# A change to a kernel

A Trainium2 kernel in raw Bass. Each change is traced through the code before it is run; then its result is given, and at the end why.

## The inputs

From the reference program:

~~~python
D_MODEL = 1024
BATCH = 1
SEQ = 256
DEPTH = 1
DEC_BATCH = 1
DEC_SEQ = 1024
PAST_LEN = 512
GRID_W = 64
A_HEAD_DIM = 64
A_WIDTH = D_MODEL // 2
A_HEADS = A_WIDTH // A_HEAD_DIM
A_DECAY_RANK = 64
A_ICLR_RANK = 64
A_GATE_RANK = 128
B_HEAD_DIM = 128
B_WIDTH = D_MODEL // 2
B_HEADS = B_WIDTH // B_HEAD_DIM
B_CHUNK = 64
CONV_K = 3
N_GROUPS = 4
EXPERTS_PER_GROUP = 4
N_EXPERTS = N_GROUPS * EXPERTS_PER_GROUP
EXPERT_TOP_K = 2
D_EXPERT = D_MODEL // 4
IN_SPLITS = (A_WIDTH, A_WIDTH + B_WIDTH, A_WIDTH + 2 * B_WIDTH, A_WIDTH + 2 * B_WIDTH + D_MODEL)
IN_COLS = A_WIDTH + 2 * B_WIDTH + 2 * D_MODEL
NORM_EPS = 1e-6
RWKV_GN_EPS = 64e-5
MLSTM_GN_EPS = 1e-5
kernel_name = 'bidir_rwkv7_mlstm_hmoe_diffusion_step'
~~~

The reference program's inputs, by name, type and shape:

~~~text
x_prompt: float32 [1, 256, 1024]
x_sample: float32 [1, 1024, 1024]
c: float32 [1, 1024]
c_ctx: float32 [1024]
state_rwkv: float32 [1, 1, 2, 8, 64, 64]
state_mlstm_C: float32 [1, 1, 2, 4, 128, 128]
state_mlstm_n: float32 [1, 1, 2, 4, 128]
state_mlstm_m: float32 [1, 1, 2, 4]
w_mod: float32 [1, 1024, 6144]
b_mod: float32 [1, 6144]
norm1_g: float32 [1, 1024]
norm2_g: float32 [1, 1024]
w_in: float32 [1, 1024, 3584]
rwkv_mu: float32 [1, 6, 512]
rwkv_w_r: float32 [1, 512, 512]
rwkv_w_k: float32 [1, 512, 512]
rwkv_w_v: float32 [1, 512, 512]
rwkv_w0: float32 [1, 2, 512]
rwkv_w1: float32 [1, 2, 512, 64]
rwkv_w2: float32 [1, 2, 64, 512]
rwkv_a0: float32 [1, 2, 512]
rwkv_a1: float32 [1, 2, 512, 64]
rwkv_a2: float32 [1, 2, 64, 512]
rwkv_g1: float32 [1, 512, 128]
rwkv_g2: float32 [1, 128, 512]
rwkv_k_k: float32 [1, 512]
rwkv_k_a: float32 [1, 512]
rwkv_r_k: float32 [1, 8, 64]
rwkv_ln_g: float32 [1, 512]
rwkv_ln_b: float32 [1, 512]
rwkv_w_proj: float32 [1, 512, 1024]
mlstm_conv: float32 [1, 3, 3, 512]
mlstm_w_q: float32 [1, 4, 128, 128]
mlstm_w_k: float32 [1, 4, 128, 128]
mlstm_w_v: float32 [1, 4, 128, 128]
mlstm_w_i: float32 [1, 2, 512, 4]
mlstm_b_i: float32 [1, 2, 4]
mlstm_w_f: float32 [1, 2, 512, 4]
mlstm_b_f: float32 [1, 2, 4]
mlstm_ln_g: float32 [1, 512]
mlstm_w_proj: float32 [1, 512, 1024]
w_out: float32 [1, 1024, 1024]
moe_w_group: float32 [1, 1024, 4]
moe_b_group: float32 [1, 4]
moe_w_expert: float32 [1, 1024, 16]
moe_b_expert: float32 [1, 16]
moe_w1: float32 [1, 16, 1024, 256]
moe_w3: float32 [1, 16, 1024, 256]
moe_w2: float32 [1, 16, 256, 1024]
final_norm_g: float32 [1024]
~~~

## The kernel

This version passes the check below. Parts that the changes do not touch are left out, as marked.

~~~python
from contextlib import ExitStack
import concourse.bass as bass
from concourse import mybir
F32 = mybir.dt.float32
ACT = mybir.ActivationFunctionType
ALU = mybir.AluOpType
AX = mybir.AxisListType
P = 128
D = 1024
KD = D // P
PROMPT, SAMPLE = 256, 1024
NT = PROMPT + SAMPLE
# ... lines 13 to 28 left out
    def __init__(self, engine, sem, start=0):
        self.engine, self.sem, self.n = engine, sem, start
# ... lines 31 to 36 left out
def semaphores(nc, ctx, prefix=""):
# ... lines 38 to 42 left out
    def sem(name):
        mine.append(nc.alloc_semaphore(prefix + name))
        return mine[-1]
# ... lines 46 to 54 left out
    def sb(name, shape):
        return ctx.enter_context(nc.sbuf_tensor(name, shape, F32))
    c.vec = sb("vec", [P, NVEC])
    c.ident = sb("ident", [P, P])
# ... lines 59 to 81 left out
def phase_ab(c):
    nc, io = c.nc, c.io
    with ExitStack() as ctx:
        sem = semaphores(nc, ctx)
        w = c.w_first
        def shared(early, late, early_shape, late_shape):
            with nc.sbuf_tensor(early, early_shape, F32) as first:
# ... lines 89 to 123 left out
        turned, act_evac, dve_evac = sem("a_turned"), sem("a_act_evac"), sem("a_dve_evac")
# ... lines 125 to 159 left out
        def _(pe):
            def turn(n):
                b, k = divmod(n, KD)
                first, width = BLOCKS[b]
                if k == 0:
                    tiles = (first + width) // P
                    pe.wait_ge(dve_scaled, (tiles + 1) // 2)
                    pe.wait_ge(act_scaled, tiles // 2)
                if n >= TURN_RING:
                    pe.wait_ge(act_evac if n % 2 == 0 else dve_evac, (n - TURN_RING) // 2 + 1)
                for i in range(width // P):
                    mm = pe.transpose(turn_space(n)[:, i * P:(i + 1) * P], x[:, first // P + i, k * P:(k + 1) * P], c.ident[:, :])
                mm.then_inc(turned, 1)
# ... lines 173 to 384 left out
        def _(act):
# ... lines 386 to 418 left out
            for n in range(0, TURNS, 2):
                b, k = divmod(n, KD)
                first, width = BLOCKS[b]
                act.wait_ge(turned, n + 1)
                act.activation(c.y[:, k, first:first + width], turn_space(n)[:, 0:width], ACT.Copy).then_inc(act_evac, 1)
# ... lines 424 to 426 left out
            for half in range(2):
                act.wait_ge(mod_half, 2 * half + 2)
                for k in range(half * HALF, half * HALF + HALF):
                    for cols, gain, shift in streams(k):
                        act.activation(rounded(h_hi[:, k, cols]), c.y[:, k, cols], ACT.Identity, bias=shift, scale=gain).then_inc(h_hi_set, 1)
# ... lines 432 to 468 left out
CH = 128
NCH = NT // CH
BH = 4
# ... lines 472 to 485 left out
def phase_c_prepare(c):
    nc, io = c.nc, c.io
    with ExitStack() as ctx:
        def sb(name, shape):
            return ctx.enter_context(nc.sbuf_tensor(name, shape, F32))
        sem = semaphores(nc, ctx)
# ... lines 492 to 499 left out
        pt = ctx.enter_context(nc.psum_tensor("c_pt", [P, 2, BH, P], F32))
# ... lines 501 to 640 left out
        def _(act):
# ... lines 642 to 657 left out
            for n in range(NCH):
                act.wait_ge(tok_ready, n + 1)
                act.activation(c.ktok[:, n], pt[:, n % 2], ACT.Copy, scale=P ** -0.5).then_inc(tok_read, 1)
            for n in range(NCH, 2 * NCH):
                if n == NCH + 6:
                    act.wait_ge(gate_dve, GATE_STEPS)
                    act.activation(c.rows[:, 1], c.rows[:, 1], ACT.Exp).then_inc(inter_set, 1)
                    act.activation(c.rows[:, 2], c.rows[:, 3], ACT.Exp, scale=-1.0).then_inc(inter_set, 1)
                act.wait_ge(tok_ready, n + 1)
                act.activation(c.vtok[:, n - NCH, :, 0:P], pt[:, n % 2], ACT.Copy).then_inc(tok_read, 1)
def phase_c_scan(c, order):
    nc, io = c.nc, c.io
    before, seen, first_of, last_of = [], {}, {}, {}
    for j, (s, d, ch) in enumerate(order):
        before.append(seen.get((s, d)))
        seen[(s, d)] = j
# ... lines 674 to 681 left out
    with ExitStack() as ctx:
        def sb(name, shape):
            return ctx.enter_context(nc.sbuf_tensor(name, shape, F32))
        def pb(name, shape):
            return ctx.enter_context(nc.psum_tensor(name, shape, F32))
        sem = semaphores(nc, ctx)
# ... lines 688 to 695 left out
        gate = sb("s_gate", [P, BH, NT])
# ... lines 697 to 705 left out
        norm_act, norm_pool, turned = sem("s_norm_act"), sem("s_norm_pool"), sem("s_turned")
# ... lines 707 to 714 left out
        def _(pe):
# ... lines 716 to 745 left out
            for n, ch in enumerate(done_order):
# ... lines 747 to 751 left out
                mm.then_inc(turned, 1)
        @block.vector
        def _(dve):
# ... lines 755 to 802 left out
            for n, ch in enumerate(done_order):
                dve.wait_ge(turned, n + 1)
                cols = slice(ch * CH, (ch + 1) * CH)
                dve.tensor_tensor(yb[:, :, cols], gate[:, :, cols], turn_bank(n), ALU.mult).then_inc(y_done, 1)
        @block.scalar
        def _(act):
            def first_y(j):
                s, d, ch = order[j]
                act.wait_ge(rden_set, j + 1)
                for h in range(BH):
                    act.activation(ytok[:, ch, h], p_nu[:, j % 2, h, 0:P], ACT.Copy, scale=rden[:, j % 2, h:h + 1]).then_inc(y1_set, 1)
            for j, (s, d, ch) in enumerate(order):
                end = (CH - 1) * (1 - d)
# ... lines 816 to 824 left out
                for h in range(BH):
                    act.wait_ge(exp_set, 4 * j + h + 1)
                    act.activation(kw[:, j % 2, h], c.ktok[:, ch, h], ACT.Copy, scale=expo[:, j % 2, h, end:end + 1]).then_inc(kw_set, 1)
# ... lines 828 to 833 left out
            for n, ch in enumerate(done_order):
                if LANES[n] == "A":
                    for h in range(BH):
                        act.activation(ytok[:, ch, h], ytok[:, ch, h], ACT.Identity, bias=shift[:, ch, h:h + 1],
                                       scale=inv[:, ch, h:h + 1]).then_inc(norm_act, 1)
        @block.gpsimd
        def _(pool):
            pool.memset(eps[:, :], 1e-5).then_inc(gate_set, 1)
            for j, (s, d, ch) in enumerate(order):
                end = (CH - 1) * (1 - d)
# ... lines 844 to 853 left out
                pool.tensor_copy(decay[:, j % 4], c.bc[:, r, 1, :, end]).then_inc(masked_decay, 1)
# ... lines 855 to 870 left out
        def _(sp):
            sp.dma_start(gate[:, :, :], c.sig[0:4].rearrange("h p t -> p h t")).then_inc(gate_in, 16)
# ... lines 873 to 886 left out
        def sb(name, shape):
            return ctx.enter_context(nc.sbuf_tensor(name, shape, F32))
        sem = semaphores(nc, ctx)
# ... lines 890 to 906 left out
RC = 64
# ... lines 908 to 910 left out
def phase_d_project(c):
# ... lines 912 to 914 left out
    RING, WSLOTS = 8, 4
# ... lines 916 to 925 left out
    at = {item: n for n, item in enumerate(work)}
# ... lines 927 to 934 left out
    after = {}
# ... lines 936 to 942 left out
    with ExitStack() as ctx:
        def sb(name, shape):
            return ctx.enter_context(nc.sbuf_tensor(name, shape, F32))
        sem = semaphores(nc, ctx)
# ... lines 947 to 957 left out
        loaded, gate_in, sq_set, summed, root_set, inv_set, turned, rows_set = (sem(f"d_{n}") for n in (
# ... lines 959 to 1011 left out
        def _(dve):
# ... lines 1013 to 1043 left out
            def split_mix(q):
                dve.wait_ge(mix_hi_set, q + 1)
                dve.tensor_tensor(rounded(mix_lo[:, q % RING]), mix[:, q % 2], mix_hi[:, q % RING], ALU.subtract).then_inc(mix_split, 1)
# ... lines 1047 to 1078 left out
            for n in range(len(work)):
# ... lines 1080 to 1087 left out
                if n == invert_after:
# ... lines 1089 to 1092 left out
                    dve.wait_ge(turned, 1)
                    dve.tensor_copy(inv_rows[:, :, :], p_rows[0:2 * TILES, :].rearrange("r (f t) -> r f t", f=4)).then_inc(rows_set, 1)
        @block.tensor
        def _(pe):
# ... lines 1097 to 1102 left out
            for n, item in enumerate(work):
# ... lines 1104 to 1157 left out
                if n == at[("tokens", "v", 4, 1)]:
# ... lines 1159 to 1161 left out
                    mm.then_inc(turned, 1)
        @block.scalar
        def _(act):
            def w_high(ci):
# ... lines 1166 to 1170 left out
                act.activation(rounded(w_hi[:, ci % WSLOTS]), w[:, ci % 2], ACT.Copy).then_inc(w_hi_set, 1)
            def mix_high(q):
                act.wait_ge(mixed, q + 1)
                act.wait_ge(mix_own, q + 1)
                if q >= RING:
                    act.wait_ge(used, (q - RING) // 4 + 1)
                act.activation(rounded(mix_hi[:, q % RING]), mix[:, q % 2], ACT.Copy).then_inc(mix_hi_set, 1)
            def keep_part(k):
# ... lines 1179 to 1181 left out
                for s, (first, width) in enumerate(STREAMS):
                    x = xa_col(first)
                    act.activation(mix[:, k % 2, first:first + width], c.xa[:, k, x:x + width], ACT.Copy, scale=keep_w[:, k:k + 1]).then_inc(kept_set, 1)
# ... lines 1185 to 1195 left out
            for n, item in enumerate(work):
# ... lines 1197 to 1225 left out
                if kind == "proj" and item[1] == "k":
# ... lines 1227 to 1231 left out
                    act.activation(hid[:, f % 2], stage[:, stores.index(n) % 2], ACT.Square, scale=c.vec[:, at_:at_ + 1]).then_inc(sq_set, 1)
# ... lines 1233 to 1241 left out
        def _(pool):
            pool.memset(c.mask_w[:, :, 0, :], 1.0).then_inc(zero, 1)
            pool.memset(c.mask_w[:, :, 1, :], -1.0).then_inc(zero, 1)
            pool.memset(c.mask_g[:, :, :, :], 1.0).then_inc(zero, 1)
# ... lines 1246 to 1264 left out
PIECE = 256
PIECES = NT // PIECE
UNITS = 2 * PIECES
class Operands:
    def __init__(self, c, ctx, sem, p, tag, alone=False):
        nc = c.nc
        self.c, self.p = c, p
        self.ar, self.kb, self.pend, self.bonus = c.ar[p % 2], c.kb[p % 2], c.pend[p % 2], c.bonus[p % 3]
        def sb(name, shape):
            return ctx.enter_context(nc.sbuf_tensor(f"{tag}{name}", shape, F32))
# ... lines 1275 to 1277 left out
        if alone:
            self.eneg, self.epos = (ctx.enter_context(nc.psum_tensor(f"{tag}{n}", [P, 2, 512], F32))[:, :, 0:PIECE] for n in ("eneg", "epos"))
        else:
            self.eneg, self.epos = sb("eneg", [P, 2, PIECE]), sb("epos", [P, 2, PIECE])
        self.kd, self.kna, self.kn, self.kds = sb("kd", [P, 2, PIECE]), sb("kna", [P, 2, PIECE]), sb("kn", [P, PIECE]), sb("kds", [P, PIECE])
        self.src = sb("src", [P, PIECE])
        self.rkn_in, self.sa_in = [sem(f"u_rkn_in{i}") for i in range(self.slots_b)], [sem(f"u_sa_in{i}") for i in range(self.slots_k)]
        (self.cum_set, self.edge_set, self.eneg_set, self.epos_set, self.kd_part, self.kd_set, self.kna_set, self.kn_set,
         self.a_set, self.r_set, self.b_set, self.k_set, self.kds_set, self.src_set, self.pend_set, self.bonus_ready, self.bonus_set,
         self.v_in) = (sem("u_" + n) for n in (
            "cum_set", "edge_set", "eneg_set", "epos_set", "kd_part", "kd_set", "kna_set", "kn_set", "a_set", "r_set", "b_set",
            "k_set", "kds_set", "src_set", "pend_set", "bonus_ready", "bonus_set", "v_in"))
    def vec(self, name):
        at = VEC[name] + self.p
        return self.c.vec[:, at:at + 1]
    def load(self, sp, k):
        b, d = divmod(k, 2)
        cols = slice(PIECE * b, PIECE * b + PIECE)
# ... lines 1296 to 1306 left out
    def load_v(self, sp):
        for e in range(2):
            at = self.p * P + 64 * e
            sp.dma_start(self.c.vt[self.p % 2][64 * e:64 * e + 64], self.c.v_rows[:, at:at + 64].rearrange("(n t) v -> t n v", t=RC)).then_inc(self.v_in, 16)
# ... lines 1311 to 1314 left out
    def sums(self, dve, k):
        step = slice(None, None, 1 - 2 * (k % 2))
# ... lines 1317 to 1322 left out
    def chunked(self, t):
        return t.rearrange("p (n t) -> p n t", t=RC)
    def out(self, t, k, x):
        b, d = divmod(k, 2)
        return t[:, d, 4 * b:4 * b + 4, x, :]
    def exps(self, act, k):
        act.wait_ge(self.cum_set, k + 1)
        if k >= 2:
# ... lines 1331 to 1333 left out
            act.wait_ge(self.k_set, k - 1)
            act.wait_ge(self.b_set, k - 1)
        act.activation(self.eneg[:, k % 2], self.cum[:, k % 2], ACT.Exp, scale=-DECAY_C).then_inc(self.eneg_set, 1)
        act.activation(self.epos[:, k % 2], self.cum[:, k % 2], ACT.Exp, scale=DECAY_C).then_inc(self.epos_set, 1)
    def key_part(self, act, k):
        self.wait_sa(act, k)
        if k >= 2:
            act.wait_ge(self.k_set, k - 1)
            act.wait_ge(self.kds_set, k // 2)
        act.activation(self.kd[:, k % 2], self.sa[:, k % self.slots_k, 1], ACT.Identity, bias=self.c.one_less_ka[:, self.p:self.p + 1],
                       scale=self.vec("rwkv_k_a")).then_inc(self.kd_part, 1)
    def edge(self, engine, k):
        b, d = divmod(k, 2)
        at = 0 if d == 0 else RC - 1
        engine.wait_ge(self.kn_set, b + 1)
        engine.tensor_copy(self.out(self.ar, k, 0)[:, :, at], self.chunked(self.kn[:, :])[:, :, at]).then_inc(self.edge_set, 1)
    def keys(self, pool, k):
# ... lines 1351 to 1359 left out
        kd, a = self.kd[:, k % 2], self.sa[:, k % self.slots_k, 1]
        pool.wait_ge(self.kn_set, b + 1)
        if k >= 2:
            pool.wait_ge(self.b_set, k - 1)
        pool.tensor_tensor(self.kna[:, k % 2], self.kn[:, :], a, ALU.mult).then_inc(self.kna_set, 1)
        pool.wait_ge(self.kd_part, k + 1)
        pool.tensor_tensor(kd, kd, self.rkn[:, b % self.slots_b, 1], ALU.mult).then_inc(self.kd_set, 1)
    def a_side(self, engine, k):
        d = k % 2
        to, of = (slice(1, RC), slice(0, RC - 1)) if d == 0 else (slice(0, RC - 1), slice(1, RC))
        engine.wait_ge(self.kn_set, k // 2 + 1)
        engine.wait_ge(self.eneg_set, k + 1)
        engine.tensor_tensor(self.out(self.ar, k, 0)[:, :, to], self.chunked(self.kn[:, :])[:, :, to],
                             self.chunked(self.eneg[:, d])[:, :, of], ALU.mult).then_inc(self.a_set, 1)
    def b_side(self, engine, k):
        engine.wait_ge(self.kna_set, k + 1)
        engine.wait_ge(self.epos_set, k + 1)
        engine.tensor_tensor(self.out(self.kb, k, 1), self.chunked(self.kna[:, k % 2]), self.chunked(self.epos[:, k % 2]), ALU.mult).then_inc(self.b_set, 1)
    def k_side(self, engine, k):
        engine.wait_ge(self.kd_set, k + 1)
        engine.wait_ge(self.epos_set, k + 1)
        engine.tensor_tensor(self.out(self.kb, k, 0), self.chunked(self.kd[:, k % 2]), self.chunked(self.epos[:, k % 2]), ALU.mult).then_inc(self.k_set, 1)
    def r_side(self, engine, k):
        self.wait_rkn(engine, k // 2)
        engine.wait_ge(self.eneg_set, k + 1)
        engine.tensor_tensor(self.out(self.ar, k, 1), self.chunked(self.rkn[:, k // 2 % self.slots_b, 0]), self.chunked(self.eneg[:, k % 2]), ALU.mult).then_inc(self.r_set, 1)
    def ends(self, dve, k):
        b, d = divmod(k, 2)
        n0 = 4 * b
        first, width = (0, PROMPT // RC) if b == 0 else (PROMPT // RC, SAMPLE // RC)
        src = self.chunked(self.eneg[:, k % 2])
# ... lines 1391 to 1397 left out
    def key_sum(self, pool, b):
# ... lines 1399 to 1401 left out
        pool.tensor_tensor(self.kds[:, :], self.kd[:, 0], self.kd[:, 1], ALU.add).then_inc(self.kds_set, 1)
# ... lines 1403 to 1408 left out
    def bonus_sums(self, pe, b, bank):
# ... lines 1410 to 1412 left out
        for n in range(4):
            for half in (slice(0, 64), slice(64, 128)):
# ... lines 1415 to 1418 left out
        dve.tensor_copy(self.bonus[:, 4 * b:4 * b + 4], bank[:, 0:4]).then_inc(self.bonus_set, 1)
class Norm:
    def __init__(self, c, ctx, sem, p, tag):
        nc = c.nc
# ... lines 1423 to 1429 stand in the diff
            "gate_in", "mean_set", "centered", "squared", "var_set", "std_set", "inv_set", "scaled", "gained", "extra_set", "summed",
            "turned", "done"))
        self.batches = [(0, 8), (8, 8), (16, 4)]
    def per_chunk(self, t):
        return t.unsqueeze(2).to_broadcast([P, RCH, RC])
    def load(self, sp):
        sp.dma_start(self.gate[:, :], self.c.gate_s[self.p]).then_inc(self.gate_in, 16)
# ... lines 1437 to 1457 left out
    def scale(self, engine):
# ... lines 1459 to 1464 left out
    def extra(self, engine):
        engine.wait_ge(self.var_set, 1)
        engine.tensor_tensor(self.sq[:, :, :], self.vt[:, :, :], self.per_chunk(self.bonus[:, :]), ALU.mult).then_inc(self.extra_set, 1)
# ... lines 1468 to 1471 left out
    def turn(self, pe, g, bank):
        first, count = self.batches[g]
        pe.wait_ge(self.summed, 1)
        for n in range(count):
            for half in (slice(0, 64), slice(64, 128)):
                mm = pe.matmul(bank[half, n * RC:(n + 1) * RC], self.yt[half, first + n, :], self.c.ident[half, half], start=True, stop=True)
        mm.then_inc(self.turned, 1)
    def finish(self, dve, g, bank):
        first, count = self.batches[g]
        cols = slice(first * RC, (first + count) * RC)
        at = VEC["rwkv_ln_b"] + self.p
        dve.wait_ge(self.turned, g + 1)
        dve.wait_ge(self.gate_in, 16)
        dve.scalar_tensor_tensor(self.c.y[:, self.p, cols], bank[:, 0:count * RC], self.c.vec[:, at:at + 1], self.gate[:, cols],
# ... lines 1486 to 1489 left out
        sem = semaphores(nc, ctx, "f0_")
# ... lines 1491 to 1532 left out
def phase_d_last(c):
    nc, io = c.nc, c.io
    with ExitStack() as ctx:
        sem = semaphores(nc, ctx, "l3_")
# ... lines 1537 to 1547 left out
        def _(dve):
# ... lines 1549 to 1552 left out
            m.scale(dve)
# ... lines 1554 to 1565 left out
        def _(pe):
            for g in range(3):
                m.turn(pe, g, banks[g])
def phase_d_scan(c, p):
    nc = c.nc
    ar, kb, pend, vt, yt = c.ar[p % 2], c.kb[p % 2], c.pend[p % 2], c.vt[p % 2], c.yt[p % 2]
    builds, norms = p + 1 < HEADS_P, p >= 1
    np_, ns = PROMPT // RC, SAMPLE // RC
    steps = []
    for i in range(ns):
        steps.append((1, np_ + i, np_ + ns - 1 - i))
        if i < np_:
# ... lines 1578 to 1584 stand in the diff
        last[s] = i
        adds.append(cf in seen)
        seen.update((cf, cb))
    LEVELS = 5
    HALVES = (slice(0, 64), slice(64, 128))
    with ExitStack() as ctx:
        def sb(name, shape):
            return ctx.enter_context(nc.sbuf_tensor(f"q{p}_{name}", shape, F32))
# ... lines 1593 to 1611 stand in the diff
        p_y, p_ds = (p_yds[:, first:first + 128].rearrange("p (u s) -> p u s", u=2) for first in (0, 128))
# ... lines 1613 to 1618 stand in the diff
        block = ctx.enter_context(nc.Block())
        @block.sync
        def _(sp):
            if norms:
# ... lines 1623 to 1635 left out
        @block.tensor
        def _(pe):
            def system(i):
                s, *ch = steps[i]
# ... lines 1640 to 1670 stand in the diff
                if l == 1:
                    pe.wait_ge(ny_set, i + 1)
                    if j >= 1:
                        pe.wait_ge(x_set[h], LEVELS * j)
# ... lines 1675 to 1677 left out
                for u in range(2):
                    for half in HALVES:
                        mm = pe.matmul(p_n[h][half, u], inv[half, u], ny[half, i % 4, u, 0], start=True, stop=True)
                mm.then_inc(e_ready[h], 1)
            def advance(i, l):
# ... lines 1683 to 1685 left out
                for u in range(2):
                    for half in HALVES:
                        mm = pe.matmul(p_n[h][half, u], zz[half, h, u], inv[half, u], start=True, stop=True)
                mm.then_inc(x_ready[h], 1)
            def right_side(i):
# ... lines 1691 to 1704 stand in the diff
                pe.wait_ge(x_set[i % 2], LEVELS * (i // 2 + 1))
                for u in range(2):
                    for half in HALVES:
                        mm = pe.matmul(p_u[half, u], tf[half, i % 2, u], rs[half, u], start=True, stop=True)
# ... lines 1709 to 1731 stand in the diff
                    pe.wait_ge(m.done, g)
                if builds:
                    pe.wait_ge(o.bonus_set, 4 if g == 0 else 5)
                m.turn(pe, g, px)
# ... lines 1736 to 1738 left out
            for j in range(ROUNDS + 1):
                now, ahead, back = j < ROUNDS, j + 1 < ROUNDS, j >= 1
# ... lines 1741 to 1749 left out
                if now:
                    residual(a, 2)
                    residual(b, 2)
                    turn(a)
# ... lines 1754 to 1776 left out
                    advance(a, 4)
                    advance(b, 4)
                if back:
                    corrections(b - 2)
# ... lines 1781 to 1792 stand in the diff
                    o.bonus_sums(pe, j // 2 - 1, px)
                if norms and j >= 9:
                    turn_norm(j - 9)
            if norms:
                turn_norm(2)
        @block.vector
        def _(dve):
# ... lines 1800 to 1803 left out
            def system_masks(i):
                dve.wait_ge(w_ready, i + 1)
                if i >= 2:
                    dve.wait_ge(ny_set, i - 1)
# ... lines 1808 to 1814 stand in the diff
                dve.tensor_tensor(zz[:, h], c.two_i[:, :].unsqueeze(1).to_broadcast([P, 2, RC]), p_n[h], ALU.subtract).then_inc(z_set[h], 1)
            def carry(i):
                s, cf, cb = steps[i]
                dve.wait_ge(y_ready, i + 1)
                own.did(dve.tensor_tensor(grown, p_ds, c.s[:, s], ALU.add))
                own.settle()
                dve.tensor_tensor(c.s[:, s], grown, pend[:, cf, :].unsqueeze(2).to_broadcast([P, 2, RC]), ALU.mult).then_inc(state_set, 1)
                end = cb + (1 if cb > cf else -1)
                dst = yt[:, cf:(None if end < 0 else end):cb - cf]
                if adds[i]:
                    dve.tensor_tensor(dst, dst, p_y, ALU.add).then_inc(y_set, 1)
                else:
                    dve.tensor_copy(dst, p_y).then_inc(y_set, 1)
# ... lines 1828 to 1833 stand in the diff
                if now:
                    correction(a, 1)
                    correction(b, 1)
                    product_masks(a)
# ... lines 1838 to 1881 left out
        def _(act):
            def advanced(i, l):
                j, h = divmod(i, 2)
                act.wait_ge(x_ready[h], LEVELS * j + l)
# ... lines 1886 to 1900 stand in the diff
                if now:
                    advanced(a, 1)
                    advanced(b, 1)
                if back:
                    right(a - 2)
                if now:
                    turned(a)
# ... lines 1908 to 1921 left out
                if back:
                    corrected(b - 2)
                if now:
                    if norms and j == 2:
# ... lines 1926 to 1934 stand in the diff
        @block.gpsimd
        def _(pool):
            def plus_identity(i):
                pool.wait_ge(sm_set, i + 1)
                pool.tensor_tensor(ny[:, i % 4].rearrange("p u x s -> p (u x) s"), sm[:, i % 2].rearrange("p u x s -> p (u x) s"),
                                   c.istack[:, :].unsqueeze(1).to_broadcast([P, 4, RC]), ALU.add).then_inc(ny_set, 1)
            plus_identity(0)
            plus_identity(1)
            for j in range(ROUNDS + 1):
                ahead = j + 1 < ROUNDS
                if builds and j >= 1:
                    o.a_side(pool, j - 1)
                    o.edge(pool, j - 1)
                    o.b_side(pool, j - 1)
                    o.k_side(pool, j - 1)
                if builds and j < UNITS:
# ... lines 1951 to 1956 left out
                if norms:
                    for at, step in ((1, m.center), (5, m.scale), (6, m.apply_gain), (7, m.extra), (8, m.add_extra)):
                        if j == at:
                            step(pool)
def phase_d(c):
    nc = c.nc
    with ExitStack() as ctx:
        def sb(name, shape):
            return ctx.enter_context(nc.sbuf_tensor(name, shape, F32))
# ... lines 1966 to 1970 left out
        c.mask_w, c.mask_g = sb("d_mask_w", [P, 2, 2, RC]), sb("d_mask_g", [P, 2, 3, RC])
# ... lines 1972 to 1974 left out
        flat = c.xa[:, :, :].rearrange("p a t -> p (a t)")
        tok = [flat[:, NT * i:NT * i + NT].rearrange("p (n v) -> p n v", v=RC) for i in range(4)]
        c.yt, c.vt = tok[0:2], tok[2:4]
        c.ar = [sb(f"d_ar{i}", [P, 2, RCH, 2, RC]) for i in range(2)]
        c.kb = [sb(f"d_kb{i}", [P, 2, RCH, 2, RC]) for i in range(2)]
# ... lines 1980 to 1983 left out
NEXP, GROUPS, PER_GROUP = 16, 4, 4
DEXP = 256
HALF_T = 64
HALVES = (2 * NT + NEXP * (HALF_T - 1)) // HALF_T
CHAINS = 4
CHAIN = -(-HALVES // CHAINS)
SLOT_TILES = CHAINS * CHAIN * HALF_T // P
SKIP_ROW = 2 * NEXP * P
AHEAD = [c * CHAIN * NEXP * HALF_T // (2 * NT + NEXP * HALF_T // 2) for c in range(CHAINS)]
REPS = [("gate1", 16), ("shift2", 24), ("gain2", None), ("gate2", 40)]
def phase_e_merge(c):
    nc, io = c.nc, c.io
    with ExitStack() as ctx:
        def sb(name, shape):
            return ctx.enter_context(nc.sbuf_tensor(name, shape, F32))
        sem = semaphores(nc, ctx, "e_")
        y_hi, y_lo = sb("e_y_hi", [P, KD, NT]), sb("e_y_lo", [P, KD, NT])
# ... lines 2001 to 2042 left out
        def _(pe):
            pe.wait_ge(gathered, 8)
            pe.transpose(pr[0:64, 0:P], cols_of, c.ident[:, :]).then_inc(rows_turned, 1)
# ... lines 2046 to 2098 left out
        def _(act):
            def w_high(f):
# ... lines 2101 to 2103 left out
                act.activation(rounded(w_hi[:, f % 2]), w[:, f % 3], ACT.Copy).then_inc(w_hi_set, 1)
            def y_high(m):
                first, width = BLOCKS[m]
                act.activation(rounded(y_hi[:, :, first:first + width]), c.y[:, :, first:first + width], ACT.Copy).then_inc(y_hi_set, 1)
# ... lines 2108 to 2112 left out
            act.activation(turned_rows, pr[0:64, 0:P], ACT.Copy).then_inc(rows_set, 1)
            for f in range(1, KD):
                w_high(f)
def phase_e_rows(c):
    nc, io = c.nc, c.io
    with ExitStack() as ctx:
        def sb(name, shape):
            return ctx.enter_context(nc.sbuf_tensor(name, shape, F32))
        sem = semaphores(nc, ctx, "o_")
# ... lines 2122 to 2131 left out
        pt = ctx.enter_context(nc.psum_tensor("o_pt", [P, 2, 4, P], F32))
# ... lines 2133 to 2139 left out
        turned, ht_set, logit_ready, logit_set = (sem(n) for n in ("turned", "ht_set", "logit_ready", "logit_set"))
# ... lines 2141 to 2143 left out
        def _(sp):
            def load_x(t):
                if t >= 3:
                    sp.wait_ge(h2_stored[t % 3], 16 * (t // 3))
                    sp.wait_ge(turned, 2 * (t - 3) + 2)
# ... lines 2149 to 2167 left out
        def _(pe):
# ... lines 2169 to 2181 left out
            def turn(t):
                pe.wait_ge(h2_set, t + 1)
                for half in range(2):
                    n = 2 * t + half
                    if n >= 2:
                        pe.wait_ge(ht_set, n - 1)
                    for j in range(4):
                        k = 4 * half + j
                        mm = pe.transpose(pt[:, half, j], xh[:, t % 3, k * P:(k + 1) * P], c.ident[:, :])
                    mm.then_inc(turned, 1)
# ... lines 2192 to 2255 left out
        def _(act):
            def wo_high(n):
                half, k = slices[n]
                act.activation(rounded(wo_hi[:, half, k]), c.wo[half][:, k], ACT.Copy).then_inc(wo_hi_set, 1)
            def m_high(t):
# ... lines 2261 to 2263 left out
                act.activation(rounded(m_hi[:, t % 2]), merged[:, :, t * P:(t + 1) * P], ACT.Copy).then_inc(m_hi_set, 1)
            def turn(t):
                for half in range(2):
                    act.wait_ge(turned, 2 * t + half + 1)
                    if t >= 1 and half == 0:
                        act.wait_ge(logit_ready, t)
                    act.activation(ht[:, 4 * half:4 * half + 4], pt[:, half], ACT.Copy).then_inc(ht_set, 1)
# ... lines 2271 to 2287 left out
def phase_e_route(c):
    nc, io = c.nc, c.io
    I32 = mybir.dt.int32
    with ExitStack() as ctx:
        def sb(name, shape, dt=F32):
            return ctx.enter_context(nc.sbuf_tensor(name, shape, dt))
        sem = semaphores(nc, ctx, "r_")
        T = TILES
# ... lines 2296 to 2303 left out
        both, pos, base = sb("r_both", [P, T, NEXP]), sb("r_pos", [P, T, NEXP]), sb("r_base", [P, T + 1, NEXP])
# ... lines 2305 to 2349 left out
        def _(dve):
# ... lines 2351 to 2380 left out
            dve.tensor_tensor(both[:, :, :], pick[:, 0], pick[:, 1], ALU.add).then_inc(both_set, 1)
# ... lines 2382 to 2404 left out
            flat, flat_i = slotf[:, :, :].rearrange("p k t -> p (k t)"), c.slot[:, :, :].rearrange("p k t -> p (k t)")
# ... lines 2406 to 2443 left out
        def _(pe):
# ... lines 2445 to 2447 left out
            pe.matmul(pc[:, 1, 0:T * NEXP], c.ones[:, :], both[:, :, :].rearrange("p t e -> p (t e)"), start=True, stop=True).then_inc(counted, 1)
# ... lines 2449 to 2454 left out
def phase_f_experts(c):
    nc, io = c.nc, c.io
    RING = 2
    with ExitStack() as ctx:
        def sb(name, shape):
            return ctx.enter_context(nc.sbuf_tensor(name, shape, F32))
        sem = semaphores(nc, ctx, "f_")
# ... lines 2462 to 2466 left out
        pt = ctx.enter_context(nc.psum_tensor("f_pt", [P, 2, 4, P], F32))
# ... lines 2468 to 2471 left out
        x_in, turned, xt_set, ab_ready, o_ready = ([sem(f"{n}{i}") for i in range(RING)] for n in ("x_in", "turned", "xt_set", "ab_ready", "o_ready"))
        silu_set, prod_set, prod_turned, prod_t_set = ([sem(f"{n}{i}") for i in range(RING)] for n in ("silu_set", "prod_set", "prod_turned", "prod_t_set"))
        out_act, out_dve, out_stored = ([sem(f"{n}{i}") for i in range(RING)] for n in ("out_act", "out_dve", "out_stored"))
# ... lines 2475 to 2494 left out
        def _(pool):
# ... lines 2496 to 2499 left out
            def load_x(q):
                i, b = divmod(q, RING)
                wait_reuse(pool, turned[b], 2 * i)
# ... lines 2503 to 2530 left out
        def _(sp):
            def store(i, b):
                sp.wait_ge(out_act[b], i + 1)
                sp.wait_ge(out_dve[b], i + 1)
                sp.dma_start(c.ys[bass.ds(i * RING * P + b * P, P), :], out[:, b]).then_inc(out_stored[b], 16)
# ... lines 2536 to 2539 left out
        def _(pe):
            def turn_x(i, b):
                pe.wait_ge(x_in[b], i * 16 + 16)
                for half in range(2):
# ... lines 2544 to 2546 left out
                    mm.then_inc(turned[b], 1)
# ... lines 2548 to 2590 left out
        def _(act):
            def copy_turned(i, b):
                for half in range(2):
                    act.wait_ge(turned[b], i * 2 + (half + 1))
                    if half == 0:
                        wait_reuse(act, ab_ready[b], i)
                    act.activation(xt[:, b, 4 * half:4 * half + 4], pt[:, half], ACT.Copy).then_inc(xt_set[b], 1)
            def copy_out(i, b):
                act.wait_ge(o_ready[b], i + 1)
                wait_reuse(act, out_stored[b], i * 16)
                act.activation(out[:, b, 0:512], po[:, 0], ACT.Copy).then_inc(out_act[b], 1)
# ... lines 2602 to 2628 left out
def phase_f_combine(c):
    nc, io = c.nc, c.io
    with ExitStack() as ctx:
        def sb(name, shape):
            return ctx.enter_context(nc.sbuf_tensor(name, shape, F32))
        sem = semaphores(nc, ctx, "g_")
# ... lines 2635 to 2662 left out
        def _(dve):
            own = Own(dve, own_dve)
            def gate(t):
# ... lines 2666 to 2685 left out
        def _(act):
            def diagonals(t):
                if t >= 2:
                    act.wait_ge(joined, t - 1)
                for k in range(2):
                    act.activation(diag[:, t % 2, k], c.ident[:, :], ACT.Copy, scale=c.cw[:, k, t:t + 1]).then_inc(diag_set, 1)
# ... lines 2692 to 2712 left out
        def sb(name, shape, dt=F32):
            return ctx.enter_context(nc.sbuf_tensor(name, shape, dt))
# ... lines 2715 to 2732 left out
def program(nc, io):
    with ExitStack() as ctx:
        c = allocate(nc, ctx, io)
        with nc.sbuf_tensor("w_first", [P, KD, 256], F32) as c.w_first:
            flat = c.w_first[:, :, :].rearrange("p k n -> p (k n)")
            c.w_qkv, c.w_if = flat[:, 0:3 * BH * P], flat[:, 3 * BH * P:4 * BH * P]
            with (nc.sbuf_tensor("cs", [P, KD, 2], F32) as c.cs,
                  nc.psum_tensor("pm", [P, 4 * MOD_PARTS, 2], F32) as c.pm):
# ... lines 2741 to 2799 left out
~~~

## The check

Each version is built for the chip and then run in the instruction-level simulator with its race detector on. The run must end, and the outputs must be finite and agree with the reference within bounds. A version can fail by a data race, a semaphore race, a deadlock, NaN or inf, wrong values, a read of memory that it has not written, or a refusal by the build. The simulator fills memory that was never written with NaN and refuses most reads of bytes that still belong to an earlier tile.

## Change 1, to the kernel above

~~~diff
--- before.py
+++ after.py
@@ -1423,7 +1423,7 @@
         self.c, self.p = c, p
         self.yt, self.vt, self.bonus = c.yt[p % 2], c.vt[p % 2], c.bonus[p % 3]
         self.sq = ctx.enter_context(nc.sbuf_tensor(f"{tag}sq", [P, RCH, RC], F32))
-        self.gate = ctx.enter_context(nc.sbuf_tensor(f"{tag}gate", [P, NT], F32))
+        self.gate = c.y[:, p]
         self.mean, self.var, self.rstd = (ctx.enter_context(nc.sbuf_tensor(f"{tag}{n}", [P, RCH], F32)) for n in ("mean", "var", "rstd"))
         (self.gate_in, self.mean_set, self.centered, self.squared, self.var_set, self.std_set, self.inv_set, self.scaled, self.gained,
          self.extra_set, self.summed, self.turned, self.done) = (sem("n_" + n) for n in (
@@ -1578,7 +1578,7 @@
             steps.append((0, i, np_ - 1 - i))
     N = len(steps)
     ROUNDS = N // 2
-    RING = 3
+    RING, VRING = 3, 4
     before, last, seen, adds = [], {}, set(), []
     for i, (s, cf, cb) in enumerate(steps):
         before.append(last.get(s))
@@ -1593,19 +1593,23 @@
         def pb(name, shape):
             return ctx.enter_context(nc.psum_tensor(f"q{p}_{name}", shape, F32))
         sem = semaphores(nc, ctx, f"q{p}_")
-        gs = sb("gs", [P, RING, 2, 3, RC])
+        gs = sb("gs", [P, RING, 2, 2, 2, RC])
         tk = sb("tk", [P, RING, 2, 2, RC])
+        vu = sb("vu", [P, VRING, 2, 2, RC])
+        mask_gh = sb("mask_gh", [P, 2, 2, 2, RC])
         sm = sb("sm", [P, 2, 2, 2, RC])
         ny = sb("ny", [P, 4, 2, 2, RC])
         yy = sb("yy", [P, 2, 2, 2, RC])
         zz = sb("zz", [P, 2, 2, RC])
         tf = sb("tf", [P, 2, 2, RC])
-        rs, ut = sb("rs", [P, 2, RC]), sb("ut", [P, 2, RC])
+        rs = sb("rs", [P, 2, RC])
         grown = c.s_out[:, p]
-        p_gt, p_wt, p_tt, p_ru, p_yds = (pb(n, [P, 512]) for n in ("pg", "pw", "pt", "pru", "pyds"))
+        p_gt = pb("pgt", [P, 2, 512])
+        p_wt, p_ru, p_yds = (pb(n, [P, 512]) for n in ("pw", "pru", "pyds"))
         p_nn = [pb(f"pn{h}", [P, 512]) for h in range(2)]
-        p_g = p_gt[:, 0:384].rearrange("p (u x s) -> p u x s", u=2, x=3)
-        p_w, p_t = (t[:, 0:256].rearrange("p (u x s) -> p u x s", u=2, x=2) for t in (p_wt, p_tt))
+        p_g = p_gt[:, :, 0:256].rearrange("p h (u x s) -> p h u x s", u=2, x=2)
+        p_t = p_gt[:, :, 256:384].rearrange("p h (u s) -> p h u s", u=2)
+        p_w = p_wt[:, 0:256].rearrange("p (u x s) -> p u x s", u=2, x=2)
         px = pb("px", [P, 512])
         p_n = [t[:, 0:128].rearrange("p (u s) -> p u s", u=2) for t in p_nn]
         p_r, p_u = (p_ru[:, first:first + 128].rearrange("p (u v) -> p u v", u=2) for first in (0, 128))
@@ -1613,6 +1617,7 @@
         w_ready, g_ready, t_ready, r_ready, u_ready, y_ready = (sem(n + "_ready") for n in ("w", "g", "t", "r", "u", "y"))
         sm_set, ny_set, g_set, t_set, r_set, u_set, state_set, y_set, own_dve, zeroed = (
             sem(n) for n in ("sm_set", "ny_set", "g_set", "t_set", "r_set", "u_set", "state_set", "y_set", "own_dve", "zeroed"))
+        v_set, mask_set = sem("v_set"), sem("mask_set")
         e_ready, z_set, x_ready, x_set = ([sem(f"{n}{h}") for h in range(2)] for n in ("e_ready", "z_set", "x_ready", "x_set"))
         o = Operands(c, ctx, sem, p + 1, f"q{p}u_") if builds else None
         m = Norm(c, ctx, sem, p - 1, f"q{p}n_") if norms else None
@@ -1640,31 +1645,30 @@
                 if i >= 1:
                     pe.wait_ge(sm_set, i)
                 for u in range(2):
-                    for half in HALVES:
+                    for h, half in enumerate(HALVES):
                         a, b = ar[half, u, ch[u], 0], kb[half, u, ch[u], 1]
-                        pe.matmul(p_w[half, u, 0], a, b, start=True, stop=True)
-                    for half in HALVES:
+                        pe.matmul(p_w[HALVES[1 - h], u, 0], a, b, start=True, stop=True)
+                    for h, half in enumerate(HALVES):
                         a, b = ar[half, u, ch[u], 0], kb[half, u, ch[u], 1]
-                        mm = pe.matmul(p_w[half, u, 1], b, a, start=True, stop=True)
+                        mm = pe.matmul(p_w[HALVES[1 - h], u, 1], b, a, start=True, stop=True)
                 mm.then_inc(w_ready, 1)
             def masked_products(i):
                 s, *ch = steps[i]
                 if i >= 1:
                     pe.wait_ge(g_set, i)
+                    pe.wait_ge(t_set, i)
                 for u in range(2):
-                    for half in HALVES:
-                        pe.matmul(p_g[half, u, 0:2], kb[half, u, ch[u], 0], ar[half, u, ch[u]], start=True, stop=True)
-                    for half in HALVES:
-                        mm = pe.matmul(p_g[half, u, 2], kb[half, u, ch[u], 1], ar[half, u, ch[u], 1], start=True, stop=True)
+                    for x in range(2):
+                        for h, half in enumerate(HALVES):
+                            mm = pe.matmul(p_g[HALVES[h ^ x], h, u], kb[half, u, ch[u], x], ar[half, u, ch[u]], start=True, stop=True)
                 mm.then_inc(g_ready, 1)
             def turn(i):
                 s, *ch = steps[i]
-                if i >= 1:
-                    pe.wait_ge(t_set, i)
+                pe.wait_ge(g_set, i + 1)
                 for u in range(2):
                     for x in range(2):
-                        for half in HALVES:
-                            mm = pe.matmul(p_t[half, u, x], kb[half, u, ch[u], x], c.ident[half, half], start=True, stop=True)
+                        for h, half in enumerate(HALVES):
+                            mm = pe.matmul(p_t[HALVES[h ^ x], h, u], kb[half, u, ch[u], x], c.ident[half, half], start=True, stop=True)
                 mm.then_inc(t_ready, 1)
             def residual(i, l):
                 j, h = divmod(i, 2)
@@ -1691,14 +1695,14 @@
                 s, *ch = steps[i]
                 pe.wait_ge(g_set, i + 1)
                 if i >= 1:
-                    pe.wait_ge(u_set, i)
+                    pe.wait_ge(u_set, 2 * i)
                 if before[i] is not None:
                     pe.wait_ge(state_set, before[i] + 1)
                 for u in range(2):
-                    for half in HALVES:
-                        pe.matmul(p_r[half, u], gs[half, i % RING, u, 0], vt[half, ch[u], :], start=True, stop=False)
-                    for half in HALVES:
-                        mm = pe.matmul(p_r[half, u], ar[half, u, ch[u], 0], c.s[half, s, u], start=False, stop=True)
+                    for h, half in enumerate(HALVES):
+                        pe.matmul(p_r[HALVES[1 - h], u], gs[half, i % RING, h, u, 0], vt[half, ch[u], :], start=True, stop=False)
+                    for h, half in enumerate(HALVES):
+                        mm = pe.matmul(p_r[HALVES[1 - h], u], ar[half, u, ch[u], 0], c.s[half, s, u], start=False, stop=True)
                 mm.then_inc(r_ready, 1)
             def corrections(i):
                 pe.wait_ge(r_set, i + 1)
@@ -1709,23 +1713,28 @@
                 mm.then_inc(u_ready, 1)
             def outputs(i):
                 s, *ch = steps[i]
-                pe.wait_ge(u_set, i + 1)
+                pe.wait_ge(u_set, 2 * i + 2)
                 pe.wait_ge(t_set, i + 1)
+                pe.wait_ge(v_set, 2 * i + 2)
                 if i >= 1:
                     pe.wait_ge(state_set, i)
                     pe.wait_ge(y_set, i)
-                for u in range(2):
+                def carried(u):
+                    for h, half in enumerate(HALVES):
+                        pe.matmul(p_ds[half, u], tk[:, i % RING, h, u], vu[:, i % VRING, h, u], start=True, stop=True)
+                def inside(u, start):
+                    for h, half in enumerate(HALVES):
+                        mm = pe.matmul(p_y[half, u], gs[:, i % RING, h, u, 1], vu[:, i % VRING, h, u], start=start, stop=not start)
+                    return mm
+                def from_state(u, start):
                     for half in HALVES:
-                        pe.matmul(p_ds[half, u], tk[half, i % RING, u, 0], vt[half, ch[u], :], start=True, stop=False)
-                    for half in HALVES:
-                        pe.matmul(p_ds[half, u], tk[half, i % RING, u, 1], ut[half, u], start=False, stop=True)
-                for u in range(2):
-                    for half in HALVES:
-                        pe.matmul(p_y[half, u], gs[half, i % RING, u, 1], vt[half, ch[u], :], start=True, stop=False)
-                    for half in HALVES:
-                        pe.matmul(p_y[half, u], gs[half, i % RING, u, 2], ut[half, u], start=False, stop=False)
-                    for half in HALVES:
-                        mm = pe.matmul(p_y[half, u], ar[half, u, ch[u], 1], c.s[half, s, u], start=False, stop=True)
+                        pe.matmul(p_y[half, u], ar[half, u, ch[u], 1], c.s[half, s, u], start=start, stop=not start)
+                carried(0)
+                carried(1)
+                inside(0, True)
+                from_state(0, False)
+                from_state(1, True)
+                mm = inside(1, False)
                 mm.then_inc(y_ready, 1)
             def turn_norm(g):
                 if g >= 1:
@@ -1781,12 +1790,12 @@
                 if now:
                     residual(a, 5)
                     residual(b, 5)
+                    turn(b)
                 if back:
                     outputs(b - 2)
                 if now:
                     advance(a, 5)
                     advance(b, 5)
-                    turn(b)
                 if builds and j >= 2 and j % 2 == 0:
                     if norms and j == 10:
                         pe.wait_ge(m.done, 1)
@@ -1808,7 +1817,10 @@
                 dve.tensor_tensor(sm[:, i % 2], p_w, c.mask_w[:, :, :, :], ALU.mult).then_inc(sm_set, 1)
             def product_masks(i):
                 dve.wait_ge(g_ready, i + 1)
-                dve.tensor_tensor(gs[:, i % RING], p_g, c.mask_g[:, :, :, :], ALU.mult).then_inc(g_set, 1)
+                if i == 0:
+                    dve.wait_ge(mask_set, 6)
+                flat = "p h u x s -> p h (u x s)"
+                dve.tensor_tensor(gs[:, i % RING].rearrange(flat), p_gt[:, :, 0:256], mask_gh[:, :, :, :, :].rearrange(flat), ALU.mult).then_inc(g_set, 1)
             def correction(i, l):
                 j, h = divmod(i, 2)
                 dve.wait_ge(e_ready[h], LEVELS * j + l)
@@ -1828,6 +1840,11 @@
                 dve.wait_ge(state_set, i + 1)
             system_masks(0)
             system_masks(1)
+            for h, half in enumerate(HALVES):
+                other = HALVES[1 - h]
+                dve.tensor_copy(mask_gh[half, h], c.mask_g[half, :, 0:2]).then_inc(mask_set, 1)
+                dve.memset(mask_gh[other, h, :, 0], 0.0).then_inc(mask_set, 1)
+                dve.tensor_copy(mask_gh[other, h, :, 1], c.mask_g[other, :, 2]).then_inc(mask_set, 1)
             for j in range(ROUNDS + 1):
                 now, ahead, back = j < ROUNDS, j + 1 < ROUNDS, j >= 1
                 a, b = 2 * j, 2 * j + 1
@@ -1886,15 +1903,26 @@
                 act.activation(inverse(i, l), p_n[h], ACT.Copy).then_inc(x_set[h], 1)
             def turned(i):
                 act.wait_ge(t_ready, i + 1)
-                act.activation(tk[:, i % RING], p_t, ACT.Copy).then_inc(t_set, 1)
+                act.activation(tk[:, i % RING].rearrange("p h u s -> p h (u s)"), p_gt[:, :, 256:384], ACT.Copy).then_inc(t_set, 1)
             def right(i):
                 act.wait_ge(r_ready, i + 1)
                 act.activation(rs[:, :, :], p_r, ACT.Copy).then_inc(r_set, 1)
             def corrected(i):
                 act.wait_ge(u_ready, i + 1)
-                act.activation(ut[:, :, :], p_u, ACT.Copy, scale=-1.0).then_inc(u_set, 1)
+                for h, half in enumerate(HALVES):
+                    act.activation(vu[half, i % VRING, 1 - h], p_u[half], ACT.Copy, scale=-1.0).then_inc(u_set, 1)
+            def values(i):
+                if i >= VRING:
+                    act.wait_ge(y_ready, i - VRING + 1)
+                cf, cb = steps[i][1:]
+                end = cb + (1 if cb > cf else -1)
+                both = slice(cf, None if end < 0 else end, cb - cf)
+                for h, half in enumerate(HALVES):
+                    act.activation(vu[half, i % VRING, h], vt[half, both, :], ACT.Copy).then_inc(v_set, 1)
             if builds:
                 o.key_part(act, 0)
+            values(0)
+            values(1)
             for j in range(ROUNDS + 1):
                 now, back = j < ROUNDS, j >= 1
                 a, b = 2 * j, 2 * j + 1
@@ -1926,9 +1954,12 @@
                         m.square(act)
                     if norms and j == 4:
                         m.root(act)
+                    turned(b)
                     advanced(a, 5)
                     advanced(b, 5)
-                    turned(b)
+                    if j + 1 < ROUNDS:
+                        values(a + 2)
+                        values(b + 2)
                     if builds:
                         if j + 1 < UNITS:
                             o.key_part(act, j + 1)
~~~

### Trace

1. Hunks in order.
- Norm: `self.gate` becomes `c.y[:, p]` instead of a private [P, NT] tile.
- `VRING = 4` is added.
- Tiles: `gs` becomes [P,3,2,2,2,64]. New are `vu` [P,4,2,2,64] and `mask_gh` [P,2,2,2,64]. `ut` goes.
- PSUM: `pg` and `pt` become `pgt` [P,2,512], with g in columns 0:256 and t in 256:384 of each bank.
- Semaphores `v_set` and `mask_set` are new.
- PE: `system`, `masked_products`, `turn`, `right_side` and `outputs` get new halves and waits. `turn(b)` moves ahead of `outputs(b - 2)`.
- DVE: flat `product_masks` and six mask writes.
- ACT: `turned` reads two banks, `corrected` makes two writes, `values` is new, and `turned(b)` moves ahead of `advanced(a, 5)`.

2. Norm gate. The DMA writes `c.y[:, p]`, and `finish` writes `self.c.y[:, self.p, cols]` while reading `self.gate[:, cols]`. Input and output are then the same bytes at the same positions, with no shift. The batches (0,8), (8,8), (16,4) are disjoint, so batch 0 does not spoil the gate for batch 1. `dve.wait_ge(self.gate_in, 16)` orders load before read and write. `finish` already overwrote this row in this phase. Whether a left-out line reads `c.y[:, p-1]` earlier in the block is not shown; the printed lines show none.

3. Space. `gs` grows from 4608 to 6144 bytes (+1536), `vu` +4096, `mask_gh` +2048, `ut` −512: +7168. A scan with a Norm drops 5120, giving +2048. Scan 0 grows 7168 but holds no Norm, whose `sq` alone is 5120. The total cannot be formed. PSUM was 5 + 2 + 1 = 8 banks; it is now 2 + 3 + 2 + 1 = 8.

4. Shapes of the g product. `p_g[HALVES[h ^ x], h, u]` is [64,2,64], and rhs `ar[half, u, ch[u]]` is [64,2,64]. For head h=1, x=0 it lands on partitions 64:128 of bank 1; for x=1 on 0:64 of bank 1. Both halves, both u and all 256 columns are written, so the zero mask never multiplies an unwritten cell. Row half h always writes bank h, so two row tiles never meet in one of these banks.

5. Masks. The old slots 0, 1 were kb0·(a, r) and slot 2 was kb1·r. The new `mask_gh[half, h]` takes `mask_g[half, :, 0:2]`; the other half takes 0 for a, and slot 2 for r. This matches step 4. Six increments come from two passes of three, and `dve.wait_ge(mask_set, 6)` precedes first use.

6. Can DVE, ACT and PE meet in a `pgt` bank? For i=0: PE writes g, DVE reads on `g_ready` 1, `turn(0)` waits `g_set` 1, ACT reads on `t_ready` 1. `masked_products(1)` waits `g_set` 1 and `t_set` 1. The same chain holds at i=9 and i=19. The three engines strictly alternate.

7. Does that chain deadlock? It needs the order products(a), turn(a), products(b), turn(b) on PE. The calls of `masked_products` are left out. What is printed: DVE runs `product_masks(a)` right after the level-1 corrections, and PE has `turn(a)` right after the level-2 residuals. ACT has `turned(a)` right after `right(a - 2)`. A b-product before `turn(a)`, or a DVE `product_masks(b)` after `carry(b - 2)`, would hang, but no printed line says so. `turn(b)` needs only that DVE product, and it now sits before `outputs(b - 2)`. ACT's `turned(b)` and PE's `turn(b)` both precede level-5 advance, so their orders agree.

8. Swapped halves in the solve. `p_w[HALVES[1 - h]]` puts head h on the other half. `residual`, `advance` and `corrections` each use one `half` for operands and output, so the swap carries through. `right_side` writes `p_r[HALVES[1 - h], u]` from rows of half h in both matmuls, so accumulation stays with one row tile; `rs` then matches `tf`. `mask_w` and `istack` would need equal halves; the printed memsets span all partitions, and the selects are left out.

9. Reassembly. `corrected` writes `vu[half, slot, 1 - h]`: partitions 0:64 carry head 1, stored under index 1. `values` writes `vu[half, slot, h]`. For head 0 the lower rows are v and the upper −u. `gs[:, ., 0, u, 1]` has kb0·r low and kb1·r high, and `tk[:, ., 0, u]` has k low and b high. The K=128 sums thus equal the old pairs, with the sign from `scale=-1.0`.

10. The slice `both`. Step 0 is (1, 4, 19): start 4, step 15, end 20, giving chunks 4 and 19. Step (0, 3, 0): step −3, end −1 becomes None, giving 3 and 0. cf never equals cb, because 4 and 16 are even. Order u=0 is cf, as `ch[u]` requires.

11. Does the `vu` ring reuse a slot too early? N=20, ROUNDS=10. Before the loop slots 0, 1 are filled; round 0 fills 2, 3. Round 1 `values(4)` waits `y_ready` 1, and `values(5)` waits 2; outputs(1) is issued before PE's `advance(a, 5)`, and ACT stands after that. Round 8 writes 18, 19 waiting 15 and 16; round 9 writes none. `corrected(i)` follows the wait of `values(i)` on ACT, so its half of the slot is free too. `outputs(i)` waits `v_set` 2i+2 and `u_set` 2i+2, covering all four writes in one engine's increment order.

12. `u_set` now counts two per step. `right_side` waits 2i, meaning corrected(i−1) has finished with the bank and `rs` is free. Both printed waits were changed; `carry` uses none.

13. Accumulation bits. The Trainium skill's PSUM page says a first matmul clears the bank's bits on its quadrants. Order in the `pyds` bank: ds(0), ds(1) are complete single matmuls; inside(0) starts, from_state(0) adds; from_state(1) starts, inside(1) adds. No group is open when another starts. Half-row matmuls next to full-row ones overlap in rows where they share a quadrant, and the TensorE page gives in-order completion. `mm` is returned by `inside(1, False)`, so the increment sits on the last matmul.

14. `tk` ring of 3: turned(b) reuses the slot of b−3 = a−2. The earlier `turn(b)` still has to follow `outputs(a - 2)`, whose call is left out; DVE's `gs` ring needs that output done before product_masks(b) as well, and `turn(b)` waits `g_set` b+1. `outputs(b - 2)` uses another slot.

15. Operands. ACT and DVE each read two PSUM banks in one instruction, which the errata page allows on trn2. DVE takes one PSUM input and one SBUF. Partial-partition copies start at 0 or 64.

16. Weighing: no fault is found. Among the remaining doubts are the unseen call order of the b products, the SBUF total, and other use of `c.y`. The riskiest new access is ACT's read of the t columns in banks shared with g, closed by `pe.wait_ge(g_set, i + 1)` in `turn` and `pe.wait_ge(t_set, i)` in `masked_products`. The forecast is a pass.

Verdict before the run: it passes the check (chance of passing: 82 in 100).

### Result

The version passed the check. It also gave the right result on a Trainium2 chip.

## Why change 1 passed

A near version failed with a data race:

~~~text
RaceCondition: Serialization hazard (Pool instruction with Q7 core 4 writing SBUF partitions 64-79 then Pool instruction with Q7 core 0 writing SBUF partitions 64-79): the earlier instruction is Pool instruction #167 and engine Pool is only synchronized with Pool instructions through #165 when the current instruction issues; two Q7 cores both reading, or both writing, the same 16 SBUF partitions at the same time can corrupt data and hang the Pool engine (seen on trn2 hardware). Make the Pool engine wait for the earlier instruction's completion before it issues the current one.
Earlier instruction:
[cut]
~~~

From that version to this one (the hunks that bear on the fault; 2 others are left out):

~~~diff
--- before.py
+++ after.py
@@ -1375,15 +1375,9 @@
         engine.wait_ge(self.kna_set, k + 1)
         engine.wait_ge(self.epos_set, k + 1)
-        self.into_kb(engine, k, 1, self.kna).then_inc(self.b_set, 1)
-    def into_kb(self, engine, k, x, values):
-        for h in range(2):
-            half = slice(64 * h, 64 * h + 64)
-            op = engine.tensor_tensor(self.out(self.kb[half], k, x if h == 0 else 1 - x), self.chunked(values[half, k % 2]),
-                                      self.chunked(self.epos[half, k % 2]), ALU.mult)
-        return op
+        engine.tensor_tensor(self.out(self.kb, k, 1), self.chunked(self.kna[:, k % 2]), self.chunked(self.epos[:, k % 2]), ALU.mult).then_inc(self.b_set, 1)
     def k_side(self, engine, k):
         engine.wait_ge(self.kd_set, k + 1)
         engine.wait_ge(self.epos_set, k + 1)
-        self.into_kb(engine, k, 0, self.kd).then_inc(self.k_set, 1)
+        engine.tensor_tensor(self.out(self.kb, k, 0), self.chunked(self.kd[:, k % 2]), self.chunked(self.epos[:, k % 2]), ALU.mult).then_inc(self.k_set, 1)
     def r_side(self, engine, k):
         self.wait_rkn(engine, k // 2)
@@ -1847,4 +1841,9 @@
             system_masks(0)
             system_masks(1)
+            for h, half in enumerate(HALVES):
+                other = HALVES[1 - h]
+                dve.tensor_copy(mask_gh[half, h], c.mask_g[half, :, 0:2]).then_inc(mask_set, 1)
+                dve.memset(mask_gh[other, h, :, 0], 0.0).then_inc(mask_set, 1)
+                dve.tensor_copy(mask_gh[other, h, :, 1], c.mask_g[other, :, 2]).then_inc(mask_set, 1)
             for j in range(ROUNDS + 1):
                 now, ahead, back = j < ROUNDS, j + 1 < ROUNDS, j >= 1
@@ -1913,6 +1912,16 @@
                 for h, half in enumerate(HALVES):
                     act.activation(vu[half, i % VRING, 1 - h], p_u[half], ACT.Copy, scale=-1.0).then_inc(u_set, 1)
+            def values(i):
+                if i >= VRING:
+                    act.wait_ge(y_ready, i - VRING + 1)
+                cf, cb = steps[i][1:]
+                end = cb + (1 if cb > cf else -1)
+                both = slice(cf, None if end < 0 else end, cb - cf)
+                for h, half in enumerate(HALVES):
+                    act.activation(vu[half, i % VRING, h], vt[half, both, :], ACT.Copy).then_inc(v_set, 1)
             if builds:
                 o.key_part(act, 0)
+            values(0)
+            values(1)
             for j in range(ROUNDS + 1):
                 now, back = j < ROUNDS, j >= 1
@@ -1949,4 +1958,7 @@
                     advanced(a, 5)
                     advanced(b, 5)
+                    if j + 1 < ROUNDS:
+                        values(a + 2)
+                        values(b + 2)
                     if builds:
                         if j + 1 < UNITS:
@@ -1958,23 +1970,8 @@
                 pool.tensor_tensor(ny[:, i % 4].rearrange("p u x s -> p (u x) s"), sm[:, i % 2].rearrange("p u x s -> p (u x) s"),
                                    c.istack[:, :].unsqueeze(1).to_broadcast([P, 4, RC]), ALU.add).then_inc(ny_set, 1)
-            def values(i):
-                if i >= VRING:
-                    pool.wait_ge(y_ready, i - VRING + 1)
-                for h, half in enumerate(HALVES):
-                    for u in range(2):
-                        v = pool.tensor_copy(vu[half, i % VRING, h, u], vt[half, steps[i][1 + u], :])
-                    v.then_inc(v_set, 1)
             plus_identity(0)
             plus_identity(1)
-            for h, half in enumerate(HALVES):
-                other = HALVES[1 - h]
-                pool.tensor_copy(mask_gh[half, h], c.mask_g[half, :, 0:2]).then_inc(mask_set, 1)
-                pool.memset(mask_gh[other, h, :, 0], 0.0).then_inc(mask_set, 1)
-                pool.tensor_copy(mask_gh[other, h, :, 1], c.mask_g[other, :, 2]).then_inc(mask_set, 1)
             for j in range(ROUNDS + 1):
                 ahead = j + 1 < ROUNDS
-                if j < ROUNDS:
-                    values(2 * j)
-                    values(2 * j + 1)
                 if builds and j >= 1:
                     o.a_side(pool, j - 1)
~~~

The easiest place to break is engine choice for half-partition work. The new layout needs writes that start at partition 64: `mask_gh[other, h, :, 0]`, `vu[half, i % VRING, h]`.

The near version gave these to Pool, along with the split `into_kb`. Its message has core 4, then core 0, writing partitions 64-79. Counting cores from the operand's start (settled fact), the earlier instruction started at 0 and the later at 64. Pool was synchronized only through #165 when the later one issued, with #167 still open. The message does not name the pair. Likely it is a full-width write such as `plus_identity(1)` followed by an upper-half write of the mask loop, but `into_kb` and `values` had the same shape.

Here the masks stand on DVE (`dve.memset(mask_gh[other, h, :, 0], 0.0)`) and the values on ACT (`act.activation(vu[half, i % VRING, h], ...)`). `b_side` and `k_side` are again one full-width `tensor_tensor` each. The Pool compute operands printed for the scan span all partitions from 0, so a given core keeps its partitions.

The shared PSUM banks hold separately: `turn` waits `g_set` i+1 and `masked_products` waits `t_set` i.

The trace in hindsight. Steps 6 and 11 carried the forecast: the `pgt` hand-offs and the `vu` ring, with waits of 1 and 2 for values 4 and 5, and 15 and 16 for values 18 and 19.

Step 13 is false in "No group is open when another starts". `inside(0, True)` opens the lower and the upper half's groups before `from_state(0, False)` closes either. They are safe because they lie in different quadrants.

Step 1 lists the new half-partition writes under DVE and ACT, but no step asked whether that choice of engine matters, which is what broke the near version. None traced who loads `vt` before ACT's `values(0)`.

Steps 2, 3, 7, 8 and 14 rested partly on left-out lines. The pass settles for this build the space, the b-product order, the equal mask halves, the `tk` ring and other use of `c.y`.

To carry over. When a change adds or splits work into 64-partition halves, check which engine runs each half: on Pool, an instruction starting at partition 64 after an unfinished one that starts at 0 and reaches past partition 64 puts two Q7 cores on the same partitions unless Pool waits for the earlier one.
